# A change to a kernel

A Trainium2 kernel in Tile. Each change is traced through the code before it is run; then its result is given, and at the end why.

## The inputs

From the reference program:

~~~python
D_MODEL = 1024
BATCH = 1
SEQ = 256
DEPTH = 2
D_MIX = D_MODEL
D_RG = D_MIX // 2
RG_BLOCKS = 8
RG_BLOCK_W = D_RG // RG_BLOCKS
CONV_W = 4
RG_C = 8.0
GLA_HEADS = 4
GLA_VD = D_MIX - D_RG
GLA_KD = GLA_VD // 2
GLA_DK = GLA_KD // GLA_HEADS
GLA_DV = GLA_VD // GLA_HEADS
GLA_RANK = 16
GLA_TAU = 16.0
GLA_CHUNK = 64
D_IN = 2 * D_RG + 2 * GLA_KD + 2 * GLA_VD + GLA_RANK
D_FF = 2816
N_EXPERTS = 8
TOP_K = 2
N_DENSE = (DEPTH + 1) // 2
N_MOE = DEPTH // 2
EPS = 1e-6
CHUNK = 64
Q_BLOCK = 128
MLA_HEADS = 8
Q_LORA = 384
KV_LORA = 256
QK_NOPE = 64
QK_ROPE = 32
V_HEAD = 64
ROPE_THETA = 10000.0
MLSTM_HEADS = 8
MLSTM_HEAD_DIM = 64
MLSTM_W = MLSTM_HEADS * MLSTM_HEAD_DIM
MLSTM_CONV = 4
FFN_CONV = 3
MLA_W = MLA_HEADS * V_HEAD
IN_SIZES = (Q_LORA, KV_LORA, QK_ROPE,
            MLSTM_W, MLSTM_W, MLSTM_W, MLSTM_W,
            MLSTM_HEADS, MLSTM_HEADS,
            D_MODEL, D_MODEL)
IN_COLS = sum(IN_SIZES)
_drawn_inputs = setup_inputs
def setup_inputs(seed=0):
    out = dict(first_inputs(seed))
    for name, value in second_inputs(seed + 1).items():
        if name != "x":
            out[name + "_2"] = value
    return out
def setup_inputs(seed=0):
    import zlib
    import numpy as np
    out = dict(_drawn_inputs(seed))
    spreads = {}
    factors = {'rg_conv_b': 4.186,
     'rg_ba': 8.0,
     'rg_bx': 8.0,
     'gla_bg': 3.702,
     'gla_norm_g': 3.716,
     'norm_mix_w_2': 8.0,
     'q_norm_w_2': 8.0,
     'kv_norm_w_2': 8.0,
     'mlstm_conv_b_2': 64.0,
     'mlstm_head_norm_w_2': 8.0,
     'norm_ffn_w_2': 5.994,
     'ffn_conv_b_2': 6.382,
     'final_norm_w_2': 8.128}
    for name, (base, spread) in spreads.items():
        noise = np.random.default_rng([zlib.crc32(name.encode()), seed]).standard_normal(out[name].shape)
        drawn = base * np.exp(spread * noise) if base else spread * noise
        out[name] = __import__('jax').numpy.asarray(drawn.astype(out[name].dtype))
    for name, factor in factors.items():
        out[name] = (out[name] * factor).astype(out[name].dtype)
    return out
~~~

## The kernel

This version passes the check below. Parts that the changes do not touch are left out, as marked.

~~~python
from contextlib import ExitStack
import numpy as np
import concourse.bass as bass
from concourse import mybir
F32 = mybir.dt.float32
F32R = mybir.dt.float32r
I32 = mybir.dt.int32
U32 = mybir.dt.uint32
AF = mybir.ActivationFunctionType
ALU = mybir.AluOpType
AX = mybir.AxisListType
PSUM = bass.MemoryType.PSUM
P = 128
D = 1024
S = 256
KC = 8
EPS = 1e-6
DFF = 2816
NEXP = 8
# ... lines 20 to 25 left out
def constants():
    blocks, off = [], 0
    def put(name, a):
        nonlocal off
        full = np.zeros((P, a.shape[1]), np.float32)
        full[: a.shape[0]] = a
        CONST_COLS[name] = (off, a.shape[1])
        off += a.shape[1]
        blocks.append(full)
    i = np.arange(P)
    put("ident", np.eye(P))
    put("ones", np.ones((P, P)))
    put("lower", (i[:, None] < i[None, :]).astype(np.float32))
    same = (i[:, None] // 64) == (i[None, :] // 64)
# ... lines 40 to 46 stand in the diff
    g1 = np.zeros((32, P))
    g2 = np.zeros((32, P))
    for r in range(32):
        g1[r, 64 + r] = 1.0
        g1[r, 96 + swap[r]] = 1.0
        g2[r, 64 + swap[r]] = 1.0
        g2[r, 96 + r] = 1.0
    put("perm1", g1)
    put("perm2", g2)
    inv = (np.float32(10000.0) ** (-np.arange(16, dtype=np.float32) / np.float32(16)))[i % 16]
    put("inv", inv[:, None])
    first = (i % 32) < 16
    put("sgn_q", np.where(first, 1.0, -1.0)[:, None])
    put("sgn_k", np.where((i < 96) == first, -1.0, 1.0)[:, None])
    return np.concatenate(blocks, 1).astype(np.float32)
constants()
NCONST = sum(n for _, n in CONST_COLS.values())
class Kern:
    KP = 2
    def __init__(self, tc, A, out, ctx, dbg=None):
        self.tc, self.nc, self.A, self.out, self.ctx = tc, tc.nc, A, out, ctx
        self.dbg = dbg or {}
        pool = lambda name, **kw: ctx.enter_context(tc.tile_pool(name=name, **kw))
        self.cp = pool("const", bufs=1)
        self.wp = pool("wts", bufs=6)
        self.xp = pool("acts", bufs=1)
        self.ps = pool("psum", bufs=4, space=PSUM)
        self.uid = 0
        self.extra, self.turn = None, 0
    def nm(self, s):
        self.uid += 1
        return f"{s}_{self.uid}"
    def t(self, pool, shape, tag, dt=F32, bufs=None):
        kw = {} if bufs is None else {"bufs": bufs}
        return pool.tile(list(shape), dt, tag=tag, name=self.nm(tag), **kw)
    def bank(self, tag="mm", shape=(P, 512)):
        return self.ps.tile(list(shape), F32, tag=tag, name=self.nm(tag))
# ... lines 84 to 92 left out
    def stage(self, shape):
        if self.extra:
# ... lines 95 to 97 left out
            if self.turn < NEXTRA + NNRM:
                return self.scr(shape)
        return self.t(self.wp, shape, "ws", bufs=5)
    def wload(self, src, kc, n):
# ... lines 102 to 105 left out
        self.nc.sync.dma_start(out=f, in_=src.rearrange("(k p) n -> p k n", p=P))
        self.nc.scalar.copy(h, f)
        self.nc.vector.tensor_tensor(l, f, h, ALU.subtract)
        return h, l
    def pieces(self, src, nk, c0, n):
        k = 0
        while k < nk:
            kc = min(self.KP * 512 // n, nk - k)
            h, l = self.wload(src[k * P:(k + kc) * P, c0:c0 + n], kc, n)
# ... lines 115 to 117 left out
    def mm3(self, out, a, b, start, stop):
        mm = self.nc.tensor.matmul
        mm(out, lhsT=a[0], rhs=b[0], start=start, stop=False)
        mm(out, lhsT=a[0], rhs=b[1], start=False, stop=False)
        mm(out, lhsT=a[1], rhs=b[0], start=False, stop=stop)
    def wstat(self, src, c0, n, hT, nk=KC, tag="mm"):
        nt = n // P
        banks = [self.bank(tag, (P, 2, S)) for _ in range((nt + 1) // 2)]
        for k, wh, wl in self.pieces(src, nk, c0, n):
            for c in range(nt):
                cs = slice(c * P, (c + 1) * P)
                last = k == nk - 1 and (c % 2 == 1 or c == nt - 1)
                self.mm3(banks[c // 2][:, c % 2], (wh[:, cs], wl[:, cs]),
                         (hT[0][:, k, :], hT[1][:, k, :]), k == 0 and c % 2 == 0, last)
        return banks
    def xstat(self, src, c0, n, hT, nk=KC, tag="mm"):
        banks = [self.bank(tag) for _ in range(2)]
        for k, wh, wl in self.pieces(src, nk, c0, n):
            for t in range(2):
                ts = slice(t * P, (t + 1) * P)
                self.mm3(banks[t][:, :n], (hT[0][:, k, ts], hT[1][:, k, ts]), (wh, wl), k == 0, k == nk - 1)
        return banks
    def split(self, h, l, src):
        self.nc.scalar.copy(h, src)
        self.nc.vector.tensor_tensor(l, src, h, ALU.subtract)
    def split_scaled(self, h, l, src, w):
        self.nc.scalar.activation(h, src, AF.Copy, scale=w)
        self.nc.vector.scalar_tensor_tensor(l, src, w, h, op0=ALU.mult, op1=ALU.subtract)
    def transpose(self, out, in_):
        n = in_.shape[0]
        self.nc.tensor.transpose(out, in_, self.ident[:n, :n])
    def setup(self):
# ... lines 150 to 153 left out
        self.ones = self.c["ones"]
        self.nhalf = self.t(self.cp, (P, 8), "nhalf")
# ... lines 156 to 163 left out
        def columns(specs, tag, eng, pre=None):
# ... lines 165 to 181 left out
        v2 = lambda ap: ap.rearrange("t (r p) -> (t r) p", p=P)
# ... lines 183 to 187 left out
        self.XT = self.t(self.xp, (P, KC, S), "XT")
        def load_x():
# ... lines 190 to 197 left out
            for b in range(4):
# ... lines 199 to 203 left out
                nc.scalar.copy(self.XT[:, 2 * b:2 * b + 2], ps)
        self.load_x = load_x
        def soon():
            specs = []
            for i in range(2):
# ... lines 209 to 211 left out
                specs.append((("rg_conv_w", i), v2(A["rg_conv_w"][i]), 16))
# ... lines 213 to 218 left out
        self.rw = self.t(self.cp, (P, KC, NEXP), "rw")
        def later():
            nc.gpsimd.dma_start(out=self.rw, in_=A["router_w"][0].rearrange("(k p) e -> p k e", p=P))
            specs = []
            for i in range(2):
# ... lines 224 to 226 left out
                specs.append((("mlstm_conv_w_2", i), v2(A["mlstm_conv_w_2"][i]), 32))
# ... lines 228 to 236 left out
    def scr(self, shape, dt=F32):
        return self.t(self.xp, shape, "nrm", dt, 6)
    def softplus8(self, pool, lam):
# ... lines 240 to 242 left out
        z, w, w2, acc, m, r = tmp
        nc.scalar.activation(z, lam, AF.Abs)
        nc.scalar.activation(z, z, AF.Exp, scale=-1.0)
# ... lines 246 to 248 left out
        nc.vector.tensor_tensor(w2, w, w, ALU.mult)
        nc.vector.memset(acc, 1.0 / 17)
        for d in (15, 13, 11, 9, 7, 5, 3, 1):
            nc.vector.tensor_tensor(acc, acc, w2, ALU.mult)
# ... lines 253 to 255 left out
        nc.vector.tensor_scalar(acc, acc, 2.0, None, op0=ALU.mult)
        nc.vector.tensor_tensor(acc, acc, m, ALU.add)
        res = self.t(self.cp, (P, n), self.nm("sp8"))
        nc.vector.tensor_scalar(res, acc, 8.0, None, op0=ALU.mult)
        return res
    def ada_unit(self, i, grp):
# ... lines 262 to 264 left out
        acc = self.t(self.xp, (P, D), "ada", bufs=2)
        for k in range(KC):
            f = self.t(self.wp, (P, D), "ws", bufs=5)
            nc.sync.dma_start(out=f, in_=w[k * P:(k + 1) * P, grp * D:(grp + 1) * D])
# ... lines 269 to 277 left out
    def ada_finish(self):
        if self.ada_open is None:
            return
        nc = self.nc
        i, grp, acc = self.ada_open
        self.ada_open = None
        li = i % 2
        ps = self.bank("mm")
# ... lines 286 to 288 left out
        m = self.modcol(i, grp)
# ... lines 290 to 299 left out
        self.ada_finish()
    def modcol(self, i, grp):
        return self.mod[i][:, grp * 8:grp * 8 + 8]
    def need(self, i, *grps):
        while not {(i, g) for g in grps} <= self.ada_done:
            next(self.ada_it, None)
        if self.ada_open is not None and self.ada_open[:2] in {(i, g) for g in grps}:
            self.ada_finish()
    def rstd(self, ss, n, count, tag="rstd"):
        nc = self.nc
        v = self.t(self.xp, (P, n), tag + "v", bufs=4)
        nc.vector.tensor_scalar(v, ss, 1.0 / count, EPS, op0=ALU.mult, op1=ALU.add)
# ... lines 312 to 328 stand in the diff
    def bcast_rstd(self, ss, count):
        return self.bcast(self.rstd(ss, 2, count, tag="rstd2"))
    def bcast(self, r):
        nc = self.nc
        ps = self.bank("mm")
        for t in range(2):
            nc.tensor.matmul(ps[:, t * P:(t + 1) * P], lhsT=r[:, t:t + 1].to_broadcast([P, P]), rhs=self.ident,
                             start=(t == 0), stop=(t == 1))
        return ps[:, :S]
    def double_norm(self, g, gsc):
        nc = self.nc
        w = self.t(self.cp, (P, KC, 2), "onesg")
        nc.vector.memset(w[:, :, 0], 1.0)
        nc.vector.tensor_tensor(w[:, :, 1], g, g, ALU.mult)
        gg = self.t(self.cp, (P, KC), "gscg")
        nc.vector.tensor_tensor(gg, g, gsc, ALU.mult)
        ps = self.bank("mm", (P, 2, 2))
        for k in range(KC):
            sq = self.t(self.xp, (P, S), "sq", bufs=3)
            nc.scalar.activation(sq, self.XT[:, k], AF.Square)
# ... lines 349 to 360 stand in the diff
                nc.vector.scalar_tensor_tensor(self.XT[:, k], self.XT[:, k], g[:, k:k + 1], rb1, op0=ALU.mult, op1=ALU.mult)
        return gg, rb2, apply
    def norm_mod(self, sh, gsc, only_f=False, rb=None):
        nc = self.nc
        rb = self.token_rstd() if rb is None else rb
        if not only_f:
            h = self.t(self.xp, (P, KC, S), "hTh", F32R)
            l = self.t(self.xp, (P, KC, S), "hTl", F32R)
        fs = []
        for q in range(2):
            f = self.scr((P, 4, S))
            for j in range(4):
                k = q * 4 + j
                nc.vector.scalar_tensor_tensor(f[:, j], self.XT[:, k], gsc[:, k:k + 1], rb, op0=ALU.mult, op1=ALU.mult)
                if only_f:
                    nc.scalar.activation(f[:, j], f[:, j], AF.Identity, bias=sh[:, k:k + 1])
                else:
                    nc.scalar.activation(h[:, k], f[:, j], AF.Identity, bias=sh[:, k:k + 1])
                    nc.vector.scalar_tensor_tensor(l[:, k], f[:, j], sh[:, k:k + 1], h[:, k], op0=ALU.add, op1=ALU.subtract)
            fs.append(f)
        return fs if only_f else (h, l)
    def residual(self, acc, gate):
        for k in range(KC):
            self.nc.vector.scalar_tensor_tensor(self.XT[:, k], acc[k // 2][:, k % 2], gate[:, k:k + 1], self.XT[:, k],
                                                op0=ALU.mult, op1=ALU.add)
    def final_norm(self, g, dst=None):
        nc = self.nc
        rb = self.token_rstd()
        for k in range(KC):
            nc.vector.scalar_tensor_tensor(self.XT[:, k], self.XT[:, k], g[:, k:k + 1], rb, op0=ALU.mult, op1=ALU.mult)
        if dst is not None:
            self.emit(dst)
    def emit(self, dst):
        nc = self.nc
        for t in range(2):
            o = self.scr((P, D))
            for q in range(2):
                ps = self.bank("mm", (P, 4, P))
                for j in range(4):
                    self.transpose(ps[:, j], self.XT[:, q * 4 + j, t * P:(t + 1) * P])
                (nc.scalar.copy if q else nc.vector.tensor_copy)(o[:, q * 512:(q + 1) * 512], ps.rearrange("p a b -> p (a b)"))
                nc.sync.dma_start(out=dst[t * P:(t + 1) * P, q * 512:(q + 1) * 512], in_=o[:, q * 512:(q + 1) * 512])
    def acc_banks(self):
        return [self.bank("acc", (P, 2, S)) for _ in range(4)]
    def down(self, acc, src, r0, nk, aT, first, last):
        for k in range(0, nk, self.KP):
            kc = min(self.KP, nk - k)
            for n in range(2):
                wh, wl = self.wload(src[r0 + k * P:r0 + (k + kc) * P, n * 512:(n + 1) * 512], kc, 512)
                for c in range(4):
                    cs = slice(c * P, (c + 1) * P)
                    for j in range(kc):
                        kk = k + j
                        self.mm3(acc[n * 2 + c // 2][:, c % 2], (wh[:, j, cs], wl[:, j, cs]), (aT[0][:, kk], aT[1][:, kk]),
                                 first and kk == 0 and c % 2 == 0, last and kk == nk - 1 and c % 2 == 1)
    def hybrid(self, i, hT, mp):
        nc, A, col = self.nc, self.A, self.col
        w_in = A["w_in"][i]
        T = lambda shape, tag, dt=F32, bufs=None: self.t(mp, shape, tag, dt, bufs)
        mixH = T((P, KC, S), "mixH", F32R)
        mixL = T((P, KC, S), "mixL", F32R)
        fw = T((P, KC, 16), "fw")
        nc.gpsimd.dma_start(out=fw, in_=w_in[:, 2560:2576].rearrange("(k p) n -> p k n", p=P))
        fh, fl = T((P, KC, 16), "fwh", F32R), T((P, KC, 16), "fwl", F32R)
        self.split(fh, fl, fw)
# ... lines 426 to 428 left out
        for nme in ("rg_wa", "rg_wx"):
# ... lines 430 to 434 left out
            bd.append(b)
        qk = self.wstat(w_in, 1024, 512, hT)
        ps = self.bank("acc")
# ... lines 438 to 441 left out
        ps = self.bank("acc", (P, 2, S))
# ... lines 443 to 446 left out
        for hp in range(2):
            nc.vector.tensor_scalar(mn[:, hp * S:(hp + 1) * S], ps[:, hp], bg[:, hp:hp + 1], 0.0, op0=ALU.add, op1=ALU.min)
            nc.scalar.activation(ax[:, hp * S:(hp + 1) * S], ps[:, hp], AF.Abs, bias=bg[:, hp:hp + 1])
        nc.scalar.activation(ax, ax, AF.Exp, scale=-1.0)
        nc.scalar.activation(ax, ax, AF.Ln, bias=self.one_col)
        nc.vector.tensor_tensor(mn, mn, ax, ALU.subtract)
# ... lines 453 to 457 left out
        nc.vector.tensor_tensor(ch(d1), ch(B), ch(B)[:, :, 31:32].to_broadcast([P, 8, 64]), ALU.subtract)
        nc.vector.tensor_tensor(ch(d2), ch(B)[:, :, 63:64].to_broadcast([P, 8, 64]), ch(B), ALU.subtract)
        nc.scalar.activation(e1, d1, AF.Exp, scale=1.0 / 16)
        nc.scalar.activation(e2, d1, AF.Exp, scale=-1.0 / 16)
        nc.scalar.activation(e3, B, AF.Exp, scale=1.0 / 16)
        nc.scalar.activation(d2, d2, AF.Exp, scale=1.0 / 16)
        dec = T((P, 8), "dec")
        nc.scalar.activation(dec, ch(B)[:, :, 63], AF.Exp, scale=1.0 / 16)
# ... lines 466 to 489 left out
        ps = self.bank("acc", (P, 4, P))
# ... lines 491 to 496 left out
        for n in range(3):
# ... lines 498 to 504 left out
            for q in range(2):
                rr, cc = slice(q * 64, q * 64 + 64), slice(q * P, (q + 1) * P)
# ... lines 507 to 516 left out
        for c in range(4):
            x = px[c // 2][:, c % 2]
            nc.scalar.activation(u[:, c], x, AF.Identity, bias=cb[:, c:c + 1], scale=cw[:, 12 + c:13 + c])
# ... lines 520 to 525 left out
        for t in range(2):
            g = T((P, 4, P), f"G{t}")
            nc.scalar.activation(g, pg[t].rearrange("p (a b) -> p a b", a=4), AF.Silu)
            G.append(g)
        for t in range(2):
# ... lines 531 to 542 left out
            nc.vector.tensor_reduce(ss, sq, AX.X, ALU.add)
            r = self.rstd(ss, 4, P, tag="rstd4")
            og = self.scr((P, 4, P))
# ... lines 546 to 550 left out
            self.split_scaled(mixH[:, 4:8, t * P:(t + 1) * P], mixL[:, 4:8, t * P:(t + 1) * P], ps, col["gla_norm_g", i])
        r_, i_ = self.scr((P, 4, S)), self.scr((P, 4, S))
        ba, bx, rc = col["rg_ba", i], col["rg_bx", i], col["rg_c", i]
        for c in range(4):
# ... lines 555 to 557 left out
            nc.scalar.activation(r_[:, c], ps[:, 0], AF.Sigmoid, bias=ba[:, c:c + 1])
            nc.scalar.activation(i_[:, c], ps[:, 1], AF.Sigmoid, bias=bx[:, c:c + 1])
            nc.vector.tensor_scalar(r_[:, c], r_[:, c], rc[:, c:c + 1], None, op0=ALU.mult)
        s_, d_ = self.scr((P, 4, S)), self.scr((P, 4, S))
        nc.scalar.activation(s_, r_, AF.Tanh)
        a_ = r_
        nc.scalar.activation(a_, r_, AF.Exp, scale=-1.0)
# ... lines 565 to 575 left out
        for b in range(2):
            nc.scalar.activation(gg[:, 2 * b:2 * b + 2], pgt[b], AF.Gelu_apprx_tanh)
            nc.vector.tensor_tensor(gg[:, 2 * b:2 * b + 2], gg[:, 2 * b:2 * b + 2], d_[:, 2 * b:2 * b + 2], ALU.mult)
            self.split(mixH[:, 2 * b:2 * b + 2], mixL[:, 2 * b:2 * b + 2], gg[:, 2 * b:2 * b + 2])
        acc = self.acc_banks()
# ... lines 581 to 584 left out
    def swiglu(self, hT, fp):
        nc, A = self.nc, self.A
        w1, w3, w2 = A["ffn_w1"][0], A["ffn_w3"][0], A["ffn_w2"][0]
        groups = [(g * 512, min(512, DFF - g * 512)) for g in range((DFF + 511) // 512)]
        acc = None
        pend = None
        for c0, n in groups + [(None, 0)]:
            cur = None
            if c0 is not None:
                h1 = self.wstat(w1, c0, n, hT)
                s = []
                for b in h1:
                    x = self.t(fp, (P, 2, S), "silu", bufs=4)
                    nc.scalar.activation(x, b, AF.Silu)
                    s.append(x)
                h3 = self.wstat(w3, c0, n, hT)
                aH = self.t(fp, (P, n // P, S), "aH", F32R, bufs=2)
                aL = self.t(fp, (P, n // P, S), "aL", F32R, bufs=2)
                for b, x in enumerate(s):
                    nc.vector.tensor_tensor(x, h3[b], x, ALU.mult)
                    self.split(aH[:, 2 * b:2 * b + 2], aL[:, 2 * b:2 * b + 2], x)
                cur = (c0, n, aH, aL)
            if acc is None:
                acc = self.acc_banks()
            if pend is not None:
                p0, pn, pH, pL = pend
                self.down(acc, w2, p0, pn // P, (pH, pL), p0 == 0, p0 + pn == DFF)
            pend = cur
        return acc
# ... lines 614 to 696 stand in the diff
                for q in range(2):
                    ps = self.bank("mm", (P, 4, P))
                    for j in range(4):
                        cs = slice((q * 4 + j) * P, (q * 4 + j + 1) * P)
                        for t in range(2):
                            for z, part in enumerate((htH, htL)):
# ... lines 703 to 709 stand in the diff
                        cs = slice((b % 2 * 2 + j) * P, (b % 2 * 2 + j + 1) * P)
# ... lines 711 to 721 stand in the diff
                cur, pend = {}, None
# ... lines 723 to 729 stand in the diff
                    out = []
                    for w in (w1, w3):
                        ps = self.bank("mm")
                        for k, wh, wl in self.pieces(w[e], KC, c0, n):
                            self.mm3(ps[:, :n], (xH[:, k], xL[:, k]), (wh, wl), k == 0, k == KC - 1)
                        if not out:
                            s = self.t(ep, (P, 512), "esilu")
                            nc.scalar.activation(s[:, :n], ps[:, :n], AF.Silu)
                        out.append(ps)
                    nc.vector.tensor_tensor(s[:, :n], out[1][:, :n], s[:, :n], ALU.mult)
                    return s
                def second_products(e, c0, n, s):
                    ps = self.bank("mm", (P, 4, P))
                    nk = n // P
                    for j in range(nk):
                        self.transpose(ps[:, j], s[:, j * P:(j + 1) * P])
                    aH, aL = self.t(ep, (P, 4, P), "eaH", F32R), self.t(ep, (P, 4, P), "eaL", F32R)
                    self.split(aH[:, :nk], aL[:, :nk], ps[:, :nk])
                    if c0 == 0:
                        cur[e]["acc"] = [self.bank("acc") for _ in range(2)]
                    acc = cur[e]["acc"]
                    for k in range(0, nk, self.KP):
                        for h in range(2):
                            wh, wl = self.wload(w2[e][c0 + k * P:c0 + (k + self.KP) * P, h * 512:(h + 1) * 512], self.KP, 512)
                            for j in range(self.KP):
                                self.mm3(acc[h], (aH[:, k + j], aL[:, k + j]), (wh[:, j], wl[:, j]),
                                         c0 == 0 and k + j == 0, c0 + n == DFF and k + j == nk - 1)
                    if c0 + n == DFF:
# ... lines 758 to 768 stand in the diff
                            collect(e + 1)
                        if pend is not None:
                            second_products(*pend)
# ... lines 772 to 821 stand in the diff
        self.rot = {n: self.t(self.cp, (P, S), "rot_" + n) for n in ("q", "c", "s")}
        pi_ = self.scr((P, S), I32)
        b1, b2 = self.scr((P, 3, S)), self.scr((P, 3, S))
        pf, ang = b1[:, 0], b1[:, 1]
        nc.gpsimd.dma_start(out=pi_, in_=self.A["positions_2"].to_broadcast([P, S]))
        nc.vector.tensor_copy(pf, pi_)
        nc.vector.tensor_scalar(ang, pf, C["inv"], None, op0=ALU.mult)
        magic = 12582912.0
        res = []
        for phase in (0.0, 0.25):
            n, r = (b1[:, 2], b2[:, 0]) if phase else (b2[:, 1], b2[:, 2])
            nc.vector.tensor_scalar(n, ang, 1.0 / TWO_PI, phase, op0=ALU.mult, op1=ALU.add)
            nc.vector.tensor_scalar(n, n, magic, None, op0=ALU.add)
            nc.vector.tensor_scalar(n, n, -magic, None, op0=ALU.add)
            c1 = 6.28125
            c2 = float(np.float32(np.round((TWO_PI - c1) * 2 ** 21) / 2 ** 21))
            c3 = float(np.float32(TWO_PI - c1 - c2))
# ... lines 839 to 841 left out
            if phase:
                nc.vector.tensor_scalar(r, r, float(np.float32(np.pi / 2)), None, op0=ALU.add)
# ... lines 844 to 846 left out
            res.append(r)
        sn, cs = res
        nc.vector.tensor_copy(self.rot["c"], cs)
        nc.vector.tensor_scalar(self.rot["s"], sn, C["sgn_k"], None, op0=ALU.mult)
        nc.vector.tensor_copy(self.rot["q"][64:96], cs[64:96])
        nc.vector.tensor_scalar(self.rot["q"][96:128], sn[96:128], C["sgn_q"][96:128], None, op0=ALU.mult)
    def chan_norm(self, F, n, count, w, H, L):
        nc = self.nc
        sq = self.scr((P, n, S))
        nc.scalar.activation(sq, F, AF.Square)
        ps = self.bank("acc")
# ... lines 858 to 861 left out
        v = self.bcast_rstd(ps[:, 0:2], count)
        for k in range(n):
            nc.vector.scalar_tensor_tensor(F[:, k], F[:, k], w[:, k:k + 1], v, op0=ALU.mult, op1=ALU.mult)
        self.split(H, L, F)
    def mixer2(self, i, hT, mp):
        nc, A, col = self.nc, self.A, self.col
        w_in = A["w_in_2"][i]
        T = lambda shape, tag, dt=F32, bufs=None: self.t(mp, shape, tag, dt, bufs)
        E8 = lambda dt=F32: T((P, 8, S), "e8", dt, 4)
        E4 = lambda shape, dt=F32: self.t(self.xp, shape, "nrm", dt, 6)
# ... lines 872 to 879 left out
        self.split(gh, gl, gw)
# ... lines 881 to 885 left out
        (qH, qL), (vH, vL) = [[T((P, n, S), "y4", F32R, 4) for _ in range(2)] for n in (3, 2)]
        nc.scalar.copy(Fq[:, 0:2], b1[0])
# ... lines 888 to 891 left out
        nc.scalar.copy(Fk[:, 1], b2[0][:, 0])
# ... lines 893 to 898 left out
        def conv(g):
            bs = self.wstat(w_in, 672 + g * 512, 512, hT)
            for b in range(2):
                for j in range(2):
                    c = g * 4 + b * 2 + j
                    x, u = bs[b][:, j], mqk[:, c]
                    nc.scalar.activation(u, x, AF.Identity, bias=cb[:, c:c + 1], scale=cw[:, 24 + c:25 + c])
# ... lines 906 to 909 left out
            nc.scalar.activation(mqk[:, g * 4:g * 4 + 4], mqk[:, g * 4:g * 4 + 4], AF.Silu)
# ... lines 911 to 915 left out
        nc.scalar.activation(ig, pgate[:8, :S], AF.Identity, bias=gb[:8])
        nc.scalar.activation(tmp, pgate[32:40, :S], AF.Abs, bias=gb[32:40])
        nc.vector.tensor_scalar(mn, pgate[32:40, :S], gb[32:40], 0.0, op0=ALU.add, op1=ALU.min)
        nc.scalar.activation(tmp, tmp, AF.Exp, scale=-1.0)
        nc.scalar.activation(tmp, tmp, AF.Ln, bias=self.one_col[:8])
        nc.vector.tensor_tensor(lf, mn, tmp, ALU.subtract)
        nc.vector.tensor_tensor_scan(Bc, self.c["seg"][:8, :S], lf, 0.0, op0=ALU.mult, op1=ALU.add)
        a = ig
        nc.vector.tensor_tensor(a, ig, Bc, ALU.subtract)
        m = T((8, 5), "mst")
        nc.vector.memset(m[:, 0:1], 0.0)
        seg1 = self.ones[:8, :64]
        for n in range(4):
            cs = slice(n * 64, (n + 1) * 64)
# ... lines 930 to 932 left out
        wi, fl, ws, nM = R[:, 0], R[:, 1], R[:, 2], R[:, 3]
# ... lines 934 to 939 left out
        ps = self.bank("acc", (P, 2, 4, 8))
# ... lines 941 to 946 left out
        ps = self.bank("acc", (P, 4, 4))
# ... lines 948 to 974 left out
        for g in range(2):
            wh, wl = self.wload(A["w_ukv_2"][i][:, g * 512:(g + 1) * 512], 2, 512)
            for b in range(2):
                ps = self.bank("acc", (P, 2, S))
                for hh in range(2):
                    cs = slice((b * 2 + hh) * P, (b * 2 + hh + 1) * P)
# ... lines 981 to 993 left out
        ps = self.bank("acc", (P, 2, S))
# ... lines 995 to 1166 left out
        acc = self.acc_banks()
        self.down(acc, A["w_out_2"][i], 0, 8, (mH, mL), True, True)
        return acc
    def conv_ffn(self, i, hT, fp):
        nc, A, col = self.nc, self.A, self.col
        wu, wd = A["ffn_w_up_2"][i], A["ffn_w_down_2"][i]
        groups = [(g * 512, min(512, DFF - g * 512)) for g in range((DFF + 511) // 512)]
        taps = [col["ffn_conv_w_2", i, j] for j in range(3)]
        cb = col["ffn_conv_b_2", i]
        acc, pend = None, None
# ... lines 1177 to 1186 left out
        for c0, n in groups + [(None, 0)]:
            cur = None
            if c0 is not None:
# ... lines 1190 to 1198 left out
                cur = (c0, n, aH, aL)
# ... lines 1200 to 1206 left out
    def run(self, stop=None, block2_only=False):
        A = self.A
# ... lines 1209 to 1214 left out
        rb = self.token_rstd()
# ... lines 1216 to 1218 left out
        for i in range(0 if not block2_only else 2, 2):
# ... lines 1220 to 1224 left out
            with self.tc.tile_pool(name=f"mix{i}", bufs=1) as mp:
# ... lines 1226 to 1233 left out
            if i == 0:
                self.rate = RATES[1]
                hT = self.norm_mod(self.modcol(i, 3), self.modcol(i, 4))
                with self.tc.tile_pool(name=f"ffn{i}", bufs=1) as fp:
# ... lines 1238 to 1250 left out
        for i in range(2, 4):
            self.need(i, 0, 1)
            if i == 2 and not block2_only:
                gg, rb, apply = self.double_norm(self.col["final_g"], self.modcol(i, 1))
# ... lines 1255 to 1261 left out
            with self.tc.tile_pool(name=f"mix{i}", bufs=1) as mp:
# ... lines 1263 to 1270 left out
            with self.tc.tile_pool(name=f"ffn{i}", bufs=1) as fp:
# ... lines 1272 to 1297 left out
~~~

## The check

Each version is built for the chip and then run in the instruction-level simulator with its race detector on. The run must end, and the outputs must be finite and agree with the reference within bounds. A version can fail by a data race, a semaphore race, a deadlock, NaN or inf, wrong values, a read of memory that it has not written, or a refusal by the build. The simulator fills memory that was never written with NaN and refuses most reads of bytes that still belong to an earlier tile. Tile gives a tile its slot at its first write; tiles of one tag take their slots in the order in which the code first writes them, while other ready work may be reordered; a deadlock over slots is found when the kernel is built.

## Change 1, to the kernel above

~~~diff
--- before.py
+++ after.py
@@ -40,7 +40,7 @@
     allowed = same & (i[:, None] <= i[None, :])
     put("causal", allowed.astype(np.float32))
     put("cap", np.where(allowed, 0.0, -1e30))
-    put("slots", np.tile(i[None, :], (P, 1)))
+    put("slots", np.tile(i[None, :] + 1, (P, 1)))
     put("experts", np.tile(np.arange(8)[None, :], (P, 1)))
     put("seg", np.tile((np.arange(512) % 64 != 0).astype(np.float32)[None, :], (P, 1)))
     swap = (i + 16) % 32
@@ -312,17 +312,15 @@
         r = self.t(self.xp, (P, n), tag, bufs=4)
         nc.gpsimd.tensor_tensor(r, v, self.nhalf[:, :n], ALU.pow)
         return r
-    def token_rms(self, also=None):
+    def token_rms(self, tag="mm"):
         nc = self.nc
-        ps = self.bank("mm")
+        ps = self.bank(tag)
         for k in range(KC):
             sq = self.t(self.xp, (P, S), "sq", bufs=3)
             nc.scalar.activation(sq, self.XT[:, k], AF.Square)
             for t in range(2):
                 nc.tensor.matmul(ps[:, t:t + 1], lhsT=sq[:, t * P:(t + 1) * P], rhs=self.one_col,
                                  start=(k == 0 and t == 0), stop=(k == KC - 1 and t == 1))
-            if also is not None:
-                also(k)
         return self.rstd(ps[:, 0:2], 2, D, tag="rstd2")
     def token_rstd(self):
         return self.bcast(self.token_rms())
@@ -349,12 +347,13 @@
             for t in range(2):
                 nc.tensor.matmul(ps[:, :, t], lhsT=sq[:, t * P:(t + 1) * P], rhs=w[:, k],
                                  start=(k == 0 and t == 0), stop=(k == KC - 1 and t == 1))
-        r1 = self.rstd(ps[:, 0], 2, D, tag="rstd2")
-        q = self.t(self.xp, (P, 2), "ss2", bufs=1)
-        nc.vector.tensor_tensor(q, r1, r1, ALU.mult)
-        nc.vector.tensor_tensor(q, q, ps[:, 1], ALU.mult)
-        r2 = self.rstd(q, 2, D, tag="rstd2")
-        nc.vector.tensor_tensor(r2, r1, r2, ALU.mult)
+        v1, v2 = self.t(self.xp, (P, 2), "ss1", bufs=1), self.t(self.xp, (P, 2), "ss2", bufs=1)
+        nc.vector.tensor_scalar(v1, ps[:, 0], 1.0 / D, EPS, op0=ALU.mult, op1=ALU.add)
+        nc.vector.scalar_tensor_tensor(v2, v1, EPS * D, ps[:, 1], op0=ALU.mult, op1=ALU.add)
+        r1, r2 = [self.t(self.xp, (P, 2), "rstd2", bufs=4) for _ in range(2)]
+        nc.vector.tensor_scalar(v2, v2, 1.0 / D, None, op0=ALU.mult)
+        for r, v in ((r2, v2), (r1, v1)):
+            nc.gpsimd.tensor_tensor(r, v, self.nhalf[:, :2], ALU.pow)
         rb2, rb1 = self.bcast(r2), self.bcast(r1)
         def apply():
             for k in range(KC):
@@ -614,83 +613,86 @@
     def moe(self, sh, gsc, mid):
         nc, A = self.nc, self.A
         w1, w3, w2 = A["moe_w1"][0], A["moe_w3"][0], A["moe_w2"][0]
+        gate = self.modcol(1, 5)
         with ExitStack() as ctx:
             mo = ctx.enter_context(self.tc.tile_pool(name="moe", bufs=1))
             T = lambda shape, tag, dt=F32, bufs=None: self.t(mo, shape, tag, dt, bufs)
             rw, rwg, rc = self.rw, T((P, KC, NEXP), "rwg"), T((P, NEXP), "rc")
             nc.vector.tensor_tensor(rwg, rw, gsc[:, :, None].to_broadcast([P, KC, NEXP]), ALU.mult)
-            ps = self.bank("mm")
+            ps = self.bank("acc")
             for k in range(KC):
                 nc.tensor.matmul(ps[:, :NEXP], lhsT=sh[:, k:k + 1].to_broadcast([P, P]), rhs=rw[:, k],
                                  start=(k == 0), stop=(k == KC - 1))
             nc.vector.tensor_copy(rc, ps[:, :NEXP])
-            ps = self.bank("mm", (P, 2, NEXP))
-            def route(k):
+            r = self.token_rms("acc")
+            ps = self.bank("acc", (P, 2, NEXP))
+            for k in range(KC):
                 for t in range(2):
                     nc.tensor.matmul(ps[:, t], lhsT=self.XT[:, k, t * P:(t + 1) * P], rhs=rwg[:, k],
                                      start=(t == 0 and k == 0), stop=(t == 1 and k == KC - 1))
-            r = self.token_rms(route)
             lg = T((P, 2, NEXP), "lg")
             for t in range(2):
                 nc.vector.scalar_tensor_tensor(lg[:, t], ps[:, t], r[:, t:t + 1], rc, op0=ALU.mult, op1=ALU.add)
-            rb = self.bcast(r)
             mx, mi = T((P, 2, 8), "mx"), T((P, 2, 8), "mi", U32)
             for t in range(2):
                 nc.vector.max(mx[:, t], lg[:, t])
                 nc.vector.max_index(mi[:, t], mx[:, t], lg[:, t])
             mf = T((P, 2, 2), "mf")
             nc.vector.tensor_copy(mf, mi[:, :, 0:2])
+            sel, gates, oh = T((P, 2, NEXP), "sel"), T((P, 2, NEXP), "gates"), T((P, 2, NEXP), "oh")
+            for t in range(2):
+                nc.vector.tensor_scalar(sel[:, t], self.c["experts"], mf[:, t, 0:1], None, op0=ALU.is_equal)
+                nc.vector.tensor_scalar(oh[:, t], self.c["experts"], mf[:, t, 1:2], None, op0=ALU.is_equal)
+            both = T((P, 2, NEXP), "both")
+            nc.vector.tensor_tensor(both, sel, oh, ALU.add)
+            ps = self.bank("acc", (P, 3, NEXP))
+            nc.tensor.matmul(ps[:, 0], lhsT=self.c["lower"], rhs=both[:, 0], start=True, stop=False)
+            nc.tensor.matmul(ps[:, 1], lhsT=self.ones, rhs=both[:, 0], start=False, stop=False)
+            nc.tensor.matmul(ps[:, 1], lhsT=self.c["lower"], rhs=both[:, 1], start=False, stop=False)
+            nc.tensor.matmul(ps[:, 2], lhsT=self.ones, rhs=both[:, 0], start=False, stop=False)
+            nc.tensor.matmul(ps[:, 2], lhsT=self.ones, rhs=both[:, 1], start=False, stop=True)
+            pos = T((P, 2, NEXP), "pos")
+            nc.vector.scalar_tensor_tensor(pos, ps[:, 0:2], 1.0, both, op0=ALU.add, op1=ALU.mult)
+            cnt, cnti = T((P, 1), "cnt"), T((P, 1), "cnti", I32)
+            nc.vector.tensor_reduce(cnt, ps[:, 2], AX.X, ALU.max)
+            nc.vector.tensor_copy(cnti, cnt)
+            htH, htL = (self.t(self.xp, (P, 2, D), n, F32R) for n in ("hTh", "hTl"))
+            for q in range(2):
+                f = self.scr((P, 4, S))
+                for j in range(4):
+                    k = q * 4 + j
+                    nc.vector.tensor_scalar(f[:, j], self.XT[:, k], gsc[:, k:k + 1], None, op0=ALU.mult)
+                for t in range(2):
+                    ps = self.bank("mm", (P, 4, P))
+                    for j in range(4):
+                        self.transpose(ps[:, j], f[:, j, t * P:(t + 1) * P])
+                    cs = slice(q * 512, (q + 1) * 512)
+                    self.split_scaled(htH[:, t, cs], htL[:, t, cs], ps.rearrange("p a b -> p (a b)"), r[:, t:t + 1])
             ex, rs = T((P, 2), "ex"), T((P, 2), "rs")
             nc.vector.tensor_tensor(ex, mx[:, :, 1], mx[:, :, 0], ALU.subtract)
             nc.scalar.activation(ex, ex, AF.Exp)
             nc.vector.tensor_scalar(rs, ex, 1.0, None, op0=ALU.add)
             nc.vector.reciprocal(rs, rs)
             nc.vector.tensor_tensor(ex, ex, rs, ALU.mult)
-            sel, gates, oh = T((P, 2, NEXP), "sel"), T((P, 2, NEXP), "gates"), T((P, 2, NEXP), "oh")
             for t in range(2):
-                nc.vector.tensor_scalar(sel[:, t], self.c["experts"], mf[:, t, 0:1], None, op0=ALU.is_equal)
-                nc.vector.tensor_scalar(oh[:, t], self.c["experts"], mf[:, t, 1:2], None, op0=ALU.is_equal)
                 nc.vector.tensor_scalar(gates[:, t], sel[:, t], rs[:, t:t + 1], None, op0=ALU.mult)
                 nc.vector.scalar_tensor_tensor(gates[:, t], oh[:, t], ex[:, t:t + 1], gates[:, t], op0=ALU.mult, op1=ALU.add)
-            nc.vector.tensor_tensor(sel, sel, oh, ALU.add)
-            ps = self.bank("acc", (P, 3, NEXP))
-            nc.tensor.matmul(ps[:, 0], lhsT=self.c["lower"], rhs=sel[:, 0], start=True, stop=False)
-            nc.tensor.matmul(ps[:, 1], lhsT=self.ones, rhs=sel[:, 0], start=False, stop=False)
-            nc.tensor.matmul(ps[:, 1], lhsT=self.c["lower"], rhs=sel[:, 1], start=False, stop=False)
-            nc.tensor.matmul(ps[:, 2], lhsT=self.ones, rhs=sel[:, 0], start=False, stop=False)
-            nc.tensor.matmul(ps[:, 2], lhsT=self.ones, rhs=sel[:, 1], start=False, stop=True)
-            pos = T((P, 2, NEXP), "pos")
-            nc.vector.scalar_tensor_tensor(pos, ps[:, 0:2], 1.0, sel, op0=ALU.add, op1=ALU.mult)
-            nc.vector.tensor_scalar(pos, pos, -1.0, None, op0=ALU.add)
-            cnt, cnti = T((P, 1), "cnt"), T((P, 1), "cnti", I32)
-            nc.vector.tensor_reduce(cnt, ps[:, 2], AX.X, ALU.max)
-            nc.vector.tensor_copy(cnti, cnt)
-            hf = self.norm_mod(sh, gsc, only_f=True, rb=rb)
-            htH, htL = (self.t(self.xp, (P, 2, D), n, F32R) for n in ("hTh", "hTl"))
-            for t in range(2):
-                for q in range(2):
-                    ps = self.bank("mm", (P, 4, P))
-                    for j in range(4):
-                        self.transpose(ps[:, j], hf[q][:, j, t * P:(t + 1) * P])
-                    cs = slice(q * 512, (q + 1) * 512)
-                    self.split(htH[:, t, cs], htL[:, t, cs], ps.rearrange("p a b -> p (a b)"))
-            YT = T((P, KC, S), "YT")
-            def dispatch(pool, e, base, dt):
-                m = self.t(pool, (P, 2, P), "pm", bufs=2)
+            def dispatch(pool, e, base, dt, pre="", bufs=2):
+                mr = self.t(pool, (P, 2, P), pre + "pmr", F32R, bufs=bufs)
                 for t in range(2):
-                    nc.vector.tensor_scalar(m[:, t], self.c["slots"], float(base), pos[:, t, e:e + 1],
+                    nc.vector.tensor_scalar(mr[:, t], self.c["slots"], float(base), pos[:, t, e:e + 1],
                                             op0=ALU.add, op1=ALU.is_equal)
-                mr = self.t(pool, (P, 2, P), "pmr", F32R, bufs=2)
-                nc.vector.tensor_copy(mr, m)
+                m = self.t(pool, (P, 2, P), pre + "pm", bufs=bufs)
+                nc.vector.tensor_copy(m, mr)
                 ps = self.bank("mm", (P, 2, P))
                 for t in range(2):
                     self.transpose(ps[:, t], m[:, t])
-                mT = self.t(pool, (P, 2, P), "pmT", dt, bufs=2)
+                mT = self.t(pool, (P, 2, P), pre + "pmT", dt, bufs=bufs)
                 nc.vector.tensor_copy(mT, ps)
                 ps = self.bank("mm")
                 for t in range(2):
                     nc.tensor.matmul(ps[:, 0:1], lhsT=m[:, t], rhs=gates[:, t, e:e + 1], start=(t == 0), stop=(t == 1))
-                sg = self.t(pool, (P, 1), "sgate", bufs=2)
+                sg = self.t(pool, (P, 1), pre + "sgate", bufs=bufs)
                 nc.vector.tensor_copy(sg, ps[:, 0:1])
                 return mr, mT.rearrange("p a b -> p (a b)"), sg
             def gather(mr, sink):
@@ -703,7 +705,7 @@
                                 nc.tensor.matmul(ps[:, j], lhsT=part[:, t, cs], rhs=mr[:, t],
                                                  start=(j == 0 and t == 0 and z == 0), stop=(j == 3 and t == 1 and z == 1))
                     sink(q, ps)
-            def combine(mT, parts, h, first):
+            def combine(mT, parts, h):
                 for b in (2 * h, 2 * h + 1):
                     ps = self.bank("mm", (P, 2, S))
                     for j in range(2):
@@ -711,11 +713,10 @@
                         for z, part in enumerate(parts):
                             nc.tensor.matmul(ps[:, j], lhsT=part[:, cs], rhs=mT, start=(j == 0 and z == 0),
                                              stop=(j == 1 and z == len(parts) - 1))
-                    y = YT[:, b * 2:b * 2 + 2]
-                    if first:
-                        nc.vector.tensor_copy(y, ps)
-                    else:
-                        nc.vector.tensor_tensor(y, y, ps, ALU.add)
+                    for j in range(2):
+                        k = b * 2 + j
+                        nc.vector.scalar_tensor_tensor(self.XT[:, k], ps[:, j], gate[:, k:k + 1], self.XT[:, k],
+                                                       op0=ALU.mult, op1=ALU.add)
             groups = [(g * 512, min(512, DFF - g * 512)) for g in range((DFF + 511) // 512)]
             with self.tc.tile_pool(name="experts", bufs=2) as ep:
                 self.extra = ep
@@ -723,7 +724,13 @@
                 def collect(e):
                     mr, mT, sg = dispatch(ep, e, 0, F32R)
                     xH, xL = self.t(ep, (P, KC, P), "xgH", F32R, XGB), self.t(ep, (P, KC, P), "xgL", F32R, XGB)
-                    gather(mr, lambda q, ps: self.split(xH[:, q * 4:q * 4 + 4], xL[:, q * 4:q * 4 + 4], ps))
+                    def sink(q, ps):
+                        for j in range(4):
+                            k = q * 4 + j
+                            nc.scalar.activation(xH[:, k], ps[:, j], AF.Identity, bias=sh[:, k:k + 1])
+                            nc.vector.scalar_tensor_tensor(xL[:, k], ps[:, j], sh[:, k:k + 1], xH[:, k],
+                                                           op0=ALU.add, op1=ALU.subtract)
+                    gather(mr, sink)
                     cur[e] = dict(x=(xH, xL), mT=mT, sg=sg)
                 def first_products(e, c0, n):
                     xH, xL = cur[e]["x"]
@@ -758,11 +765,57 @@
                         for h in range(2):
                             oH, oL = self.t(ep, (P, 512), "oeH", F32R, 1), self.t(ep, (P, 512), "oeL", F32R, 1)
                             self.split_scaled(oH, oL, acc[h], cur[e]["sg"])
-                            combine(cur[e]["mT"], (oH, oL), h, e == 0)
+                            combine(cur[e]["mT"], (oH, oL), h)
+                def spill():
+                    count = nc.values_load(cnti[0:1, 0:1], min_val=0, max_val=S)
+                    with self.tc.If(count > P):
+                        for e in range(NEXP):
+                            mr, mT, sg = dispatch(ep, e, P, F32, "s", 1)
+                            x = self.scr((P, KC, P))
+                            def sink(q, ps):
+                                for j in range(4):
+                                    k = q * 4 + j
+                                    nc.scalar.activation(x[:, k], ps[:, j], AF.Identity, bias=sh[:, k:k + 1])
+                            gather(mr, sink)
+                            acc = [self.bank("acc") for _ in range(2)]
+                            def load(src, n):
+                                w = self.scr((P, 2, 512))
+                                nc.sync.dma_start(out=w[:, :, :n], in_=src.rearrange("(k p) n -> p k n", p=P))
+                                return w
+                            for c0, n in groups:
+                                out = []
+                                for w in (w1, w3):
+                                    ps = self.bank("mm")
+                                    for k in range(0, KC, 2):
+                                        wt = load(w[e][k * P:(k + 2) * P, c0:c0 + n], n)
+                                        for j in range(2):
+                                            nc.tensor.matmul(ps[:, :n], lhsT=x[:, k + j], rhs=wt[:, j, :n],
+                                                             start=(k + j == 0), stop=(k + j == KC - 1))
+                                    out.append(ps)
+                                s = self.t(ep, (P, 512), "esilu")
+                                nc.scalar.activation(s[:, :n], out[0][:, :n], AF.Silu)
+                                nc.vector.tensor_tensor(s[:, :n], out[1][:, :n], s[:, :n], ALU.mult)
+                                ps = self.bank("mm", (P, 4, P))
+                                nk = n // P
+                                for j in range(nk):
+                                    self.transpose(ps[:, j], s[:, j * P:(j + 1) * P])
+                                a = self.t(ep, (P, 4, P), "eaH")
+                                nc.vector.tensor_copy(a[:, :nk], ps[:, :nk])
+                                for k in range(0, nk, 2):
+                                    for h in range(2):
+                                        wt = load(w2[e][c0 + k * P:c0 + (k + 2) * P, h * 512:(h + 1) * 512], 512)
+                                        for j in range(2):
+                                            nc.tensor.matmul(acc[h], lhsT=a[:, k + j], rhs=wt[:, j], start=(c0 == 0 and k + j == 0),
+                                                             stop=(c0 + n == DFF and k + j == nk - 1))
+                            for h in range(2):
+                                o = self.t(ep, (P, 512), "esilu")
+                                nc.scalar.activation(o, acc[h], AF.Copy, scale=sg)
+                                combine(mT, (o,), h)
                 collect(0)
                 for e in range(NEXP):
                     if e == 4:
                         mid()
+                        spill()
                     for c0, n in groups:
                         s = first_products(e, c0, n)
                         if c0 + n == DFF and e + 1 < NEXP:
@@ -772,50 +825,6 @@
                         pend = (e, c0, n, s)
                 second_products(*pend)
                 self.extra = None
-            count = nc.values_load(cnti[0:1, 0:1], min_val=0, max_val=S)
-            with self.tc.tile_pool(name="spill", bufs=2) as fp, self.tc.If(count > P):
-                for e in range(NEXP):
-                    mr, mT, sg = dispatch(fp, e, P, F32)
-                    x = self.t(fp, (P, KC, P), "fx")
-                    gather(mr, lambda q, ps: nc.scalar.copy(x[:, q * 4:q * 4 + 4], ps))
-                    acc = [self.bank("acc") for _ in range(2)]
-                    def load(src, n):
-                        w = self.t(fp, (P, 2, 512), "fw")
-                        nc.sync.dma_start(out=w[:, :, :n], in_=src.rearrange("(k p) n -> p k n", p=P))
-                        return w
-                    for c0, n in groups:
-                        out = []
-                        for w in (w1, w3):
-                            ps = self.bank("mm")
-                            for k in range(0, KC, 2):
-                                wt = load(w[e][k * P:(k + 2) * P, c0:c0 + n], n)
-                                for j in range(2):
-                                    nc.tensor.matmul(ps[:, :n], lhsT=x[:, k + j], rhs=wt[:, j, :n],
-                                                     start=(k + j == 0), stop=(k + j == KC - 1))
-                            out.append(ps)
-                        s = self.t(fp, (P, 512), "fs")
-                        nc.scalar.activation(s[:, :n], out[0][:, :n], AF.Silu)
-                        nc.vector.tensor_tensor(s[:, :n], out[1][:, :n], s[:, :n], ALU.mult)
-                        ps = self.bank("mm", (P, 4, P))
-                        nk = n // P
-                        for j in range(nk):
-                            self.transpose(ps[:, j], s[:, j * P:(j + 1) * P])
-                        a = self.t(fp, (P, 4, P), "fa")
-                        nc.vector.tensor_copy(a[:, :nk], ps[:, :nk])
-                        for k in range(0, nk, 2):
-                            for h in range(2):
-                                wt = load(w2[e][c0 + k * P:c0 + (k + 2) * P, h * 512:(h + 1) * 512], 512)
-                                for j in range(2):
-                                    nc.tensor.matmul(acc[h], lhsT=a[:, k + j], rhs=wt[:, j], start=(c0 == 0 and k + j == 0),
-                                                     stop=(c0 + n == DFF and k + j == nk - 1))
-                    for h in range(2):
-                        o = self.t(fp, (P, 512), "fo")
-                        nc.scalar.activation(o, acc[h], AF.Copy, scale=sg)
-                        combine(mT, (o,), h, False)
-            gate = self.modcol(1, 5)
-            for k in range(KC):
-                nc.vector.scalar_tensor_tensor(self.XT[:, k], YT[:, k], gate[:, k:k + 1], self.XT[:, k],
-                                               op0=ALU.mult, op1=ALU.add)
     def rotary(self):
         nc = self.nc
         C = self.c
~~~

### Trace

1. Hunks in diff order.
   - `slots` constants become 1..128 instead of 0..127.
   - `token_rms` loses `also` and gains a bank tag.
   - `double_norm` computes `v1`, `v2` (tags `ss1`, `ss2`) and both powers directly.
   - `moe` reads `gate` at its start, uses "acc" banks for routing, adds `both`, drops the -1 on `pos`, scales by `gsc` and `r` only, and drops `YT`.
   - `dispatch` writes `mr` first and takes a prefix and a buffer count.
   - `combine` adds straight into `XT`.
   - `collect` adds `sh` in its sink.
   - `spill()` moves into the expert loop at `e == 4`, using tags `nrm`, `esilu`, `eaH`, "acc", "mm" and the "s" prefixed ones.
   - The old tail, with its pool and final gate pass, goes.

2. Slot numbering: does an unselected token match a slot? `pos` is `(rank + 1) * both`, so it is 0 for an unselected token and 1, 2, ... for chosen ones. `slots + 0` runs 1..128: rank 0 hits column 0, rank 127 hits column 127, and 0 hits nothing. With base 128 the range is 129..256, so rank 128 hits column 0. `lower` is strict, so rank counts earlier tokens, and `ps[:, 1]` adds all of half 0. No other printed line uses `slots`. The numbering is equivalent.

3. `double_norm` algebra. The old product was r1 / sqrt(r1²·s1/D + EPS), which equals 1 / sqrt(s1/D + EPS·v1) with v1 = s0/D + EPS. The new `v2` is (v1·EPS·D + s1)/D, the same quantity. Vector reads one PSUM operand per instruction (`ps[:, 0]`, then `ps[:, 1]` beside SBUF `v1`). The gpsimd `pow` reads SBUF `v1`, `v2` and `nhalf`; the Trainium skill's PSUM page bars GpSimd from PSUM, and none of these operands is there. `v1` and `v2` are full (P, 2) tiles, fully written before being read. Tag "rstd2" keeps 4 buffers.

4. Routing banks. The "acc" tiles are first written in code order: `rc` product, square sums, logits, counts, which is four tiles for four buffers, each freed by its Vector reader. Route matmuls now follow all the square-sum matmuls and write a separate bank, so one group's start cannot clear the other's bits. In the logits bank only `t == 0 and k == 0` starts; the first write for `t = 1` finds cleared bits and overwrites, the idiom the Trainium skill gives on its PSUM page. The same holds in the `(P, 3, NEXP)` bank.

5. Is anything read before it is written in the reordered block? `sel` and `oh` are written from `mf` for both `t` before `both`; `gates` uses `sel`, which is no longer overwritten, plus `rs` and `ex`, which precede it. `cnti` comes from `cnt`, and the all-ones `lhsT` puts the totals on every partition. Each `f` has four columns of `XT * gsc` written before its transposes; `htH` and `htL` get both `t` and both `q` halves.

6. Normalised value. Originally h = x·gsc·r + sh. Now transposed `x·gsc` is split with scale `r[:, t:t+1]`; there the partition is the token, so `r` fits. After gathering, the partition is the channel and `sh[:, k:k+1]` is the right bias. Empty slots get `sh` rather than 0, giving finite expert rows; their `sg` is a sum over zero `m` columns, hence 0, and their `mT` row is zero. They add nothing.

7. `dispatch` types: `mr` is F32R holding 0 or 1, written by Vector; `m` is an F32 copy, exact. The transposes and gate product use F32 `m`; gather pairs F32R parts with F32R `mr`. In the spill, `x`, `wt`, `a`, `o` and `mT` are all F32, so each product has one dtype.

8. Accumulating into `XT`: does some later read still need the old `XT`? `f`, the route matmuls and the squares all precede the first `combine`, and Tile orders the write after those reads. Later trips use only `htH`/`htL`. Sum of gate·y over experts plus `XT` equals the old total; `combine` covers banks b = 0..3, k = 0..7, for h = 0, 1. What `mid` is stands in left-out lines, so whether it reads `XT` is not printed.

9. `gate` is now needed by the first `combine`, reached in trip `e = 1` after its first group, where it was previously needed after the loop. Its writer is `ada_finish` for (1, 5), and the `need` call for that group lies among the left-out lines of `run`. `modcol` only slices, so Tile orders against writes already issued. Printed lines neither establish nor refute that the unit finishes this early; it remains the main residue.

10. `spill` and `esilu` slots: can it deadlock? At `e == 4`, `pend` is (3, 2560, 256, s), holding one of two `esilu` slots until after the block. Inside, group 0's `s` takes the other slot and is finished by its transposes; group 1's `s` needs a slot again. Slots come from a free pool on release, so that same slot returns rather than the pending one being required. Through groups 0..5 and then `o` for h = 0 and 1, only one live tile exists at a time, since `o` ends at its combine matmuls. The next expert repeats this, and `first_products(4, 0)` takes the slot after the last `o`. No circular wait follows.

11. "acc" slots: expert 3 holds two open banks across the block. `spill` takes two more, total four; each expert's pair is released by the `o` copies before the next pair's first write. Expert 4's pair comes after `pend` finishes expert 3. The open sums sit in separate banks, so starts do not touch them. "mm": two outputs, one transpose bank, then combine banks, within four.

12. `nrm`: six slots of 4 KiB. `x` is (8, 128) F32, 4 KiB, and `load` tiles are (2, 512) F32, 4 KiB. One is held for an expert, the others rotate with DMA then matmul; staging tiles issued before the block finish without anything after it. For n = 256 only `[:, :, :n]` is loaded and only `:n` is read. `eaH` has no pending holder here because `pend` has not yet created it. Tail group: nk = 2, k = 0, both columns of `a` written.

13. Prefixed tags have one buffer: expert 1's `spmT` waits on expert 0's `combine`, all inside the block and earlier. Collected tiles of expert 4 (`pmT`, `sgate`, `xgH`) use other tags and survive. Space: the prefixed tags add about 3 KiB in `experts`, while `YT`, 8 KiB, leaves `moe`; `ss1` adds a padded few bytes.

14. Weighing. The riskiest new access is the second `esilu` write inside `spill` with a pending holder; the free-pool release of the block's own earlier tile closes it. The early read of `gate` depends on unseen lines. No printed line yields a failure, so the forecast is that the version runs to the end with matching values.

Verdict before the run: it passes the check (chance of passing: 76 in 100).

### Result

The version deadlocked.

~~~text
DeadlockException: Deadlock detected!
Tile pmr_3536_15684 (needed by I-15685, InstTensorScalarPtr from kernel.py::683) is waiting for a slot of tag 'pmr' of pool 'experts' (bufs=2); all of that tag's slots are held by pmr_3028_13678, pmr_3282_14681.
Tile esilu_1884_9421 (needed by I-9326, BassTileConditionalBlock from kernel.py::771) is waiting for a slot of tag 'esilu' of pool 'experts' (bufs=2); only 1 of that tag's slots is held (by esilu_1824_9118), but this control-flow block can't start until as many are free as its body uses.
Tile wh_2821_12876 (needed by I-12879, InstTensorCopy from kernel.py::107) is waiting for a slot of tag 'wh' of pool 'wts' (bufs=6); all of that tag's slots are held by wh_2801_12801, wh_2804_12813, wh_2807_12825, wh_2810_12837, wh_2815_12852, wh_2818_12864.
Tile ws_2861_13031 (needed by I-13034, InstDMACopy from kernel.py::106) is waiting for a slot of tag 'ws' of pool 'wts' (bufs=5); all of that tag's slots are held by ws_2820_12875, ws_2847_12980, ws_2850_12992, ws_2853_13004, ws_2858_13019.
Tile wx_2864_13043 (needed by I-13046, InstDMACopy from kernel.py::106) is waiting for a slot of tag 'wx' of pool 'experts' (bufs=4); all of that tag's slots are held by wx_2823_12887, wx_2829_12907, wx_2832_12919, wx_2844_12968.
If the tiles on a line above must be live at the same time, raise bufs= for their tag or give some of them another tag.
  line 1303, in kernel: with tile.TileContext(nc) as tc:
~~~

## Trying a fix

The decisive line is `esilu_1884_9421`: the `tc.If` block needs as many free `esilu` slots as its body uses, and of two slots `esilu_1824_9118` holds one. The holder is the `s` of expert 3's group 2560, kept in `pend`. Its transposes come in `second_products`, which the code reaches only after `spill()` and `first_products(4, 0, 512)`; their `mm` bank and `eaH` also come behind those of the block. So block and holder wait on each other, and step 10's reuse inside the body does not help. The `pmr`, `wh`, `ws` and `wx` lines concern work queued behind. The change's `spill()` call at `e == 4` set this off. Expert 3's two open `acc` banks invite the same wait. Finishing `pend` before the block frees both.

~~~diff
--- before.py
+++ after.py
@@ -816,4 +816,6 @@
                     if e == 4:
                         mid()
+                        second_products(*pend)
+                        pend = None
                         spill()
                     for c0, n in groups:
~~~

Expert 3 now ends before the block: its `esilu`, `eaH` and two `acc` slots are released by work that stands earlier in the code. Expert 4's collected tiles use tags the body does not name. With `pend` set to None, the existing test skips one call and expert 4 proceeds. No tile is added. The remaining risk is the early read of `gate`, whose writer rests on left-out lines. Chance of passing: 77 in 100.

The patched version passed the check.

The run confirms that finishing `pend` before `spill()` lets the block start; it was not run on a chip. The patch cures the fault for the check: the holder's reader now precedes the block. It gives up the overlap of expert 3's last `second_products` with `first_products(4, 0, 512)`. Calling `spill()` after the `second_products(*pend)` that follows the expert loop would be another place.

## Why change 1 failed

Tile schedules a conditional block as one unit, and by the message this one could start only when `esilu` had as many free slots as its body uses; slots returned inside the body do not count towards that start. Before the change the `If` opened after the last `second_products(*pend)`, with no `s` pending, and its tiles `fs`, `fw`, `fx` and `fa` lay in a pool of their own.

On a chip. The build stops while the instructions are being ordered, so no program exists and nothing reaches a chip.

The trace in hindsight. Step 10 went wrong. It found the holder, "holding one of two `esilu` slots until after the block", then reasoned that "Slots come from a free pool on release", as if the block's tiles were placed one by one. Tile schedules such a block as a unit, not interleaved with instructions outside. With a pending tile whose reader comes after the block, and a body that writes `esilu` for every group, that was the place to ask what the block needs before it starts. That it is charged both slots follows from the message, which has the block waiting with one of the two slots free.

Step 11 has the same gap: expert 3's two "acc" banks, open across the block, were added to the block's two as if allotted singly. The message names no "acc" wait, and the patched version closes those banks together with `esilu`, so no run tells whether they alone would have blocked. Step 12 likewise rotates `nrm` slots within the block; the patched version passes with that rotation unchanged. Step 14 named the right access and closed it with step 10's argument.

To carry over. Wherever a conditional block is placed, as here inside a software-pipelined loop, list for each tag in which its body first writes tiles the other tiles live across it whose last reader is written after it; the block starts only when as many of that tag's slots are free as its body uses (here both `esilu` slots).
